# A change to a kernel

A Trainium2 kernel in raw Bass. Each change is traced through the code before it is run; then its result is given, and at the end why.

## The inputs

From the reference program:

~~~python
D_MODEL = 2048
BATCH = 1
SEQ = 256
DEPTH = 1
MEM_LEN = 256
HEAD_DIM = 128
D_MIX = D_MODEL
N_MOBA_HEADS = D_MIX // 2 // HEAD_DIM
MOBA_WIDTH = N_MOBA_HEADS * HEAD_DIM
N_MEM_HEADS = 4
MEM_WIDTH = N_MEM_HEADS * HEAD_DIM
POOL_WIDTH = D_MIX - MOBA_WIDTH - MEM_WIDTH
POOL_WINDOWS = (2, 4, 8, 16)
N_POOL_GROUPS = len(POOL_WINDOWS)
POOL_GROUP_DIM = POOL_WIDTH // N_POOL_GROUPS
MOBA_BLOCK = 256
MOBA_TOPK = 3
QUERY_CHUNK = 32
EPS = 1e-6
IN_SIZES = (MOBA_WIDTH, MOBA_WIDTH, MOBA_WIDTH, MOBA_WIDTH,
            POOL_WIDTH, POOL_WIDTH,
            MEM_WIDTH, MEM_WIDTH)
D_IN = sum(IN_SIZES)
IN_OFFSETS = [int(o) for o in np.cumsum(IN_SIZES)[:-1]]
kernel_name = "hybrid_moba_pool_memory_layer"
_drawn_inputs = setup_inputs
def setup_inputs(seed: int = 0) -> dict:
    key = jax.random.key(seed)
    ks = jax.random.split(key, 11)
    f32 = jnp.float32
    x = jax.random.normal(ks[0], (BATCH, SEQ, D_MODEL), f32)
    mem = jax.random.normal(ks[1], (BATCH, MEM_LEN, D_MODEL), f32)
    norm_g = 1.0 + 0.02 * jax.random.normal(ks[2], (DEPTH, D_MODEL), f32)
    mem_norm_g = 1.0 + 0.02 * jax.random.normal(ks[3], (DEPTH, D_MODEL), f32)
    w_in = jax.random.normal(ks[4], (DEPTH, D_MODEL, D_IN), f32) * D_MODEL ** -0.5
    w_mem_kv = jax.random.normal(ks[5], (DEPTH, D_MODEL, 2 * MEM_WIDTH), f32) * D_MODEL ** -0.5
    w_pool = jax.random.normal(ks[6], (DEPTH, N_POOL_GROUPS, POOL_GROUP_DIM, POOL_GROUP_DIM), f32) * POOL_GROUP_DIM ** -0.5
    pool_scale = 1.0 + 0.1 * jax.random.normal(ks[7], (DEPTH, POOL_WIDTH), f32)
    w_out = jax.random.normal(ks[8], (DEPTH, D_MIX, D_MODEL), f32) * D_MIX ** -0.5
    final_norm_g = 1.0 + 0.02 * jax.random.normal(ks[9], (D_MODEL,), f32)
    return {"x": x, "mem": mem, "norm_g": norm_g, "mem_norm_g": mem_norm_g,
            "w_in": w_in, "w_mem_kv": w_mem_kv, "w_pool": w_pool,
            "pool_scale": pool_scale, "w_out": w_out, "final_norm_g": final_norm_g}
def setup_inputs(seed=0):
    import zlib
    import numpy as np
    out = dict(_drawn_inputs(seed))
    spreads = {}
    factors = {'norm_g': 7.001, 'mem_norm_g': 8.0, 'final_norm_g': 2.789}
    for name, (base, spread) in spreads.items():
        noise = np.random.default_rng([zlib.crc32(name.encode()), seed]).standard_normal(out[name].shape)
        drawn = base * np.exp(spread * noise) if base else spread * noise
        out[name] = __import__('jax').numpy.asarray(drawn.astype(out[name].dtype))
    for name, factor in factors.items():
        out[name] = (out[name] * factor).astype(out[name].dtype)
    return out
~~~

## The kernel

This version passes the check below. Parts that the changes do not touch are left out, as marked.

~~~python
from contextlib import ExitStack
import concourse.bass as bass
from concourse import mybir
F32 = mybir.dt.float32
F32R = mybir.dt.float32r
ALU = mybir.AluOpType
ACT = mybir.ActivationFunctionType
AX = mybir.AxisListType
P = 128
D = 2048
S = 256
M = 256
HD = 128
KT = D // P
COLS = 512
NF = COLS // P
TH = S // P
EPS = 1e-6
SCALE = HD ** -0.5
WINDOWS = (2, 4, 8, 16)
PAD = WINDOWS[-1] // 2
MASKED = -3.0e35
TPP = 2
PPG = KT // TPP
MC = TPP * P
RAW = 8
HALVED = 3
HIGH_FIRST = 6
MEM_CHUNKS = (1, 2, 4, 6, 8, 10, 12)
SPLIT = 4
(MK, MV, Q0, Q1, K0, K1, V0, V1, U, GA0, GA1, GP, QM, GM, OUT0) = range(15)
GROUPS = OUT0 + D // COLS
LAST = GROUPS - 1
OUT1, OUT2 = OUT0 + 1, OUT0 + 2
(M2, M3, M6, N5, M4, M1, N7) = range(GROUPS, GROUPS + 7)
BLOCKS = 2
def pair_units(one, two):
    return ((N5, 0), (M2, 0), (N5, 1), (M2, 1), (one, 4), (M3, 0), (one, 5), (M1, 0), (M3, 1), (one, 6), (M1, 1),
            (M6, 0), (one, 7), (M4, 0), (M4, 1), (M6, 1), (two, 4), (N7, 0), (two, 5), (two, 6), (N7, 1), (two, 7))
def pair_loads(one, two):
    return ((M2, 0), (M2, 1), (one, 4), (M3, 0), (one, 5), (M3, 1), (M6, 0), (M6, 1), (one, 6), (one, 7),
            (two, 4), (two, 5), (two, 6), (two, 7))
PAIRS = ((K0, K1), (V0, V1), (OUT1, OUT2))
KP, VP, OP = range(len(PAIRS))
PAIR_UNITS = tuple(pair_units(*p) for p in PAIRS)
PAIR_LOADS = tuple(pair_loads(*p) for p in PAIRS)
LOADS = PAIR_LOADS[OP] + tuple((LAST, a) for a in range(PPG))
IN_PAIR = len(PAIR_UNITS[KP])
EXTRA = 2 * (IN_PAIR - 2 * PPG)
FEWER = 2 * (2 * PPG - len(PAIR_LOADS[KP]))
K_PAIR = K0 * PPG
V_PAIR = K_PAIR + IN_PAIR
V_END = V_PAIR + IN_PAIR
PAIR = OUT1 * PPG + EXTRA
LAST_UNIT = PAIR + IN_PAIR
UNITS = LAST_UNIT + PPG
BEGIN = (K_PAIR, V_PAIR, PAIR)
OUT_PIECE = OUT1 * PPG - FEWER
FIRST_PIECE = (K_PAIR, K_PAIR + len(PAIR_LOADS[KP]), OUT_PIECE)
F6, F7 = 1, 2
SUM_STEPS = {BEGIN[q] + step: (q, f, i) for q in range(len(PAIRS))
             for step, f, i in ((2, F6, 0), (4, F6, 1), (6, F7, 0), (9, F7, 1))}
SNAPS = {(M2, 1): 0, (N5, 1): 1, (M1, 1): 2, (M4, 1): 3}
SNAPS_ORDER = (1, 0, 2, 3)
X_SUM_STEPS = {Q0 * PPG + 2: 0, Q0 * PPG + 3: 1, Q0 * PPG + 4: 2, Q0 * PPG + 5: 3}
BANK = {K0: 0, K1: 2, V0: 4, V1: 6, OUT0: 0, OUT1: 4, OUT2: 6, LAST: 0}
TOKENS_ON_ROWS = (MV, K0, K1, V0, V1)
CAUSAL_JOBS = {U: 0, GA0: 1}
MEM_JOB = GM
JOBS = (U, GA0, GM)
FACTOR = {Q0: SCALE, Q1: SCALE, QM: SCALE, GA0: 0.5, GA1: 0.5, GP: 0.5, GM: 0.5}
BRANCHES = (U, GA0, GP, GM)
MEM_ROWS = V_PAIR + 16
SQUARE_STEPS = {16: (0,), 17: (1,), 18: (2,), 19: (3,),
                V_END + 2: (4,), V_END + 3: (5,), V_END + 4: (6,), V_END + 5: (7,)}
IN_COLUMN = {Q0: 0, Q1: 1, K0: 2, K1: 3, V0: 4, V1: 5, GA0: 6, GA1: 7, U: 8, GP: 9, QM: 10, GM: 11}
X_FIRST = PPG + 2
X_GAIN, POOL_SCALE = 0, KT
X_MEAN, MEM_MEAN = 20, V_END + 6
SPREAD_WRITE, SPREAD_READ = {V_PAIR + 8: 0, V_END + PPG: 1}, {V_PAIR + 18: 0, V_END + PPG + 5: 1}
K_TWO, K_TURNED, K_COPIED = V_PAIR + 6, V_PAIR + 9, V_PAIR + 11
GATES = (GA0, GA1, GP, GM)
LAST_PARTS = (slice(0, COLS // 2), slice(COLS // 2, COLS))
STORED = (slice(0, COLS), slice(COLS, D - COLS))
def build(nc, x, mem, x_t, mem_head, columns, w_in, w_mem_kv, w_pool, w_out, final_g, out):
    with ExitStack() as ctx:
        def sb(name, shape, dt=F32, stack=ctx):
            return stack.enter_context(nc.sbuf_tensor(name, shape, dt))
        def sem(name):
            return ctx.enter_context(nc.semaphore(name))
# ... lines 91 to 94 left out
        early = ExitStack()
        xT = sb("xT", [P, KT, 2, S], F32R, early)
        early.close()
        early = ExitStack()
        f567 = sb("f567", [P, BLOCKS, 3, TPP, COLS], F32, early)
        early.close()
        w_end = sb("w_end", [P, SPLIT, 2, TPP, COLS], F32R)
        early = ExitStack()
        mem_raw = sb("mem_raw", [P, KT + KT * S], F32, early)
        x_t_raw = sb("x_t_raw", [P, KT, S], F32, early)
        early.close()
        early = ExitStack()
        sb("y_of_branches", [P, (KT - NF) * 2 * S], F32, early)
        u_pad = sb("u_pad", [P, NF, PAD + S], F32, early)
        early.close()
        early = ExitStack()
        mem_rows = sb("mem_rows", [P, TH, D], F32, early)
        early.close()
        early = ExitStack()
        x_f4 = sb("x_f4", [P, BLOCKS, TPP, COLS], F32, early)
        x_f567 = sb("x_f567", [P, BLOCKS, 3, TPP, COLS], F32, early)
        early.close()
        yT = sb("yT", [P, KT, 2, S], F32R)
        sb("past_yT", [P, 8 * KT])
        early = ExitStack()
        memT = sb("memT", [P, KT, 2, S], F32R, early)
        early.close()
        early = ExitStack()
        qT = sb("qT", [P, 2 * NF, S], F32, early)
        stage = ExitStack()
# ... lines 125 to 128 left out
        early = ExitStack()
# ... lines 130 to 134 left out
        early = ExitStack()
        qmT = sb("qmT", [P, NF, S], F32, early)
        early.close()
        early = ExitStack()
# ... lines 139 to 141 left out
        early = ExitStack()
# ... lines 143 to 146 left out
        early = ExitStack()
        mkT = sb("mkT", [P, NF, S], F32, early)
        mv = sb("mv", [P, TH, COLS], F32, early)
        early.close()
        early = ExitStack()
        mk_lo = sb("mk_lo", [P, NF, S], F32R, early)
        mv_lo = sb("mv_lo", [P, TH, COLS], F32R, early)
        early.close()
        fg = sb("fg", [P, D])
        early = ExitStack()
        rows = sb("rows", [P, TH, D], F32, early)
        early.close()
        early = ExitStack()
        probs = sb("probs", [P, NF, 2 * S], F32, early)
        probsT = sb("probsT", [P, NF, 2 * S], F32, early)
        early.close()
        early = ExitStack()
        sum_a = sb("sum_a", [P, NF, PAD + S], F32, early)
        sum_b = sb("sum_b", [P, NF, PAD + S], F32, early)
        early.close()
        early = ExitStack()
        xs_hi = sb("xs_hi", [P, BLOCKS, 4, TPP, P], F32R, early)
        xs_lo = sb("xs_lo", [P, BLOCKS, 4, TPP, P], F32R, early)
        early.close()
        early = ExitStack()
        f4 = sb("f4", [P, BLOCKS, TPP, COLS], F32, early)
        early.close()
        early = ExitStack()
# ... lines 175 to 177 left out
        early = ExitStack()
        s_lo = sb("s_lo", [P, BLOCKS, 4, TPP, P], F32R, early)
        early.close()
        mem_probsT_hi = sb("mem_probsT_hi", [P, NF, 2 * S], F32R)
        early = ExitStack()
        snap = sb("snap", [P, len(SNAPS), COLS], F32, early)
        early.close()
        early = ExitStack()
# ... lines 186 to 188 left out
        early = ExitStack()
# ... lines 190 to 212 left out
        rstd_rows = nc.dram_tensor("rstd_rows", (2, TH, P), F32, kind="Internal").ap()
        ps = ctx.enter_context(nc.psum_tensor("ps", [P, 8, 512], F32))
# ... lines 215 to 225 left out
        lo_done = sem("lo_done")
# ... lines 227 to 247 left out
        evacuated = sem("evacuated")
# ... lines 249 to 253 left out
        probsT_ready = sem("probsT_ready")
        mk_hi_done = sem("mk_hi_done")
        mk_split = sem("mk_split")
        mv_hi_done = sem("mv_hi_done")
        mv_split = sem("mv_split")
        qm_hi_done = sem("qm_hi_done")
        qm_split = sem("qm_split")
        mem_probsT_split = sem("mem_probsT_split")
        pv_done = sem("pv_done")
        att_ready = sem("att_ready")
        u_ready = sem("u_ready")
        pads_zero = sem("pads_zero")
        pooled_ready = sem("pooled_ready")
        mixed = sem("mixed")
        gate_tanh = sem("gate_tanh")
        gate_att = sem("gate_att")
        y_ready = sem("y_ready")
        y_hi = sem("y_hi")
        y_lo = sem("y_lo")
        summed = sem("summed")
        sq_done = sem("sq_done")
        weighted = sem("weighted")
        half_used = sem("half_used")
        ms2_ready = sem("ms2_ready")
        rstd2_ready = sem("rstd2_ready")
        end_weighted = sem("end_weighted")
# ... lines 280 to 300 left out
        def mem_columns(i):
            return slice(KT + MEM_CHUNKS[i] * S, KT + (*MEM_CHUNKS, KT)[i + 1] * S)
        def mem_t(kt):
            return mem_raw[:, KT + kt * S:KT + (kt + 1) * S]
        def bank0(g):
            return BANK.get(g, 4 * (g % 2))
        def in_pair(n):
            return K_PAIR <= n < V_END or PAIR <= n < LAST_UNIT
        def pair_of(n):
            return KP if n < V_PAIR else VP if n < PAIR else OP
        def unit(n):
            if in_pair(n):
                return PAIR_UNITS[pair_of(n)][n - BEGIN[pair_of(n)]]
            if n < PAIR:
                return divmod(n if n < K_PAIR else n - EXTRA, PPG)
            return LAST, n - LAST_UNIT
        def unit_in(q, g, a):
            return LAST_UNIT + a if g == LAST else BEGIN[q] + PAIR_UNITS[q].index((g, a))
        def piece_of(n):
            if in_pair(n):
                q = pair_of(n)
                return FIRST_PIECE[q] + PAIR_LOADS[q].index(unit(n)) if unit(n) in PAIR_LOADS[q] else None
            if n < PAIR:
                return n if n < K_PAIR else n - EXTRA - FEWER
            return OUT_PIECE + LOADS.index(unit(n))
        def slot(p):
            return w_raw[:, p % RAW]
        def whole_of(n):
            if piece_of(n) is not None:
                return slot(piece_of(n))
            g, i = unit(n)
            sums4, sums567 = ((x_f4, x_f567), (v_f4, x_f567), (f4, f567))[pair_of(n)]
            return sums4[:, i] if g == N5 else sums567[:, i, {M4: 0, M1: F6, N7: F7}[g]]
        def sums_done(q, f, i):
            return list(SUM_STEPS.values()).index((q, f, i)) + 1
        def snaps_done(q, s):
            return len(SNAPS) * q + SNAPS_ORDER.index(s) + 1
        def halves_of(n):
            if LAST_UNIT <= n < LAST_UNIT + SPLIT:
                return w_end[:, n % SPLIT, 0], w_end[:, n % SPLIT, 1]
            return w_hi[:, n % SPLIT], w_lo[:, n % SPLIT]
        def pieces_to_split(n):
            ahead = n - (LAST_UNIT - SPLIT)
            if ahead < 0:
                return range(n + SPLIT, n + SPLIT + 1)
            return range(min(n + SPLIT + ahead, UNITS), min(n + SPLIT + ahead + 2, UNITS))
# ... lines 347 to 349 left out
            def mem_slices(i):
                sp.dma_start(mem_raw[:, mem_columns(i)], mem_head[:, mem_columns(i)]).then_inc(mem_landed[i], 16)
            def first_half(a):
                sp.dma_start(w_raw[:, a, 0], kv_dram[0, a, :, 0]).then_inc(first_landed[a], 16)
            def second_half(a):
                sp.dma_start(w_raw[:, a, 1], kv_dram[0, a, :, 1]).then_inc(landed[a], 16)
# ... lines 356 to 374 left out
            def slot_free(q, g, a):
                sp.wait_ge(lo_done, unit_in(q, g, a) + 1)
                if g == M6:
                    sp.wait_ge(f67_done, sums_done(q, F6, a))
                if g == M3:
                    sp.wait_ge(f67_done, sums_done(q, F7, a))
            def load(p, dram, col, a):
                sp.dma_start(slot(p), dram[col, a]).then_inc(landed[p % RAW], 16)
            def pair_load(q, p, dram, g, a):
                one, two = PAIRS[q]
                g, a = {M2: (two, 2 * a), M3: (two, 2 * a + 1), M6: (one, 2 * a + 1)}.get(g, (g, a))
                load(p, dram, g - OUT0 if q == OP else IN_COLUMN[g], a)
            def first_of_sums(q, f, dst, dram, column):
                for i in range(BLOCKS):
                    sp.dma_start(dst[:, i], dram[column, 2 * i]).then_inc((f4_landed, f5_landed)[f][q][i], 16)
# ... lines 390 to 466 left out
            def rstd_of(i):
                pool.wait_ge(ms_ready, i + 1)
                pool.tensor_tensor(rstd_in[:, i], ms_in[:, i], power[:, :], ALU.pow).then_inc(rstd_ready, 1)
            def add_f4(q, dst, dram, column):
                for k in range(BLOCKS):
                    pool.wait_ge(f4_landed[q][k], 16)
                    pool.dma_start(dst[:, k], dram[column, 2 * k], accum_op=ALU.add).then_inc(f4_summed[q][k], 16)
            def add_f5(q, dst, dram, column):
                for k in range(BLOCKS):
                    pool.wait_ge(f5_landed[q][k], 16)
                    pool.dma_start(dst[:, k, 0], dram[column, 2 * k + 1], accum_op=ALU.add).then_inc(f5_summed[q][k], 16)
# ... lines 478 to 487 left out
            def block_sums(i):
                s1, s2, s3, s4 = (s_raw[:, i, j] for j in range(4))
                a11, a21 = gate[:, 0:TPP, 0:P], gate[:, 0:TPP, P:S]
                a12, a22 = gate[:, TPP:NF, 0:P], gate[:, TPP:NF, P:S]
                pool.wait_ge(y_ready, i + 1)
                pool.tensor_tensor(s1, a21, a22, ALU.subtract).then_inc(s_step, 1)
                pool.tensor_tensor(s3, a11, a21, ALU.subtract).then_inc(s_step, 1)
                pool.wait_ge(s_step, 3 * i + 1)
                pool.tensor_tensor(s2, s1, a11, ALU.subtract).then_inc(s_step, 1)
                pool.wait_ge(s_step, 3 * i + 3)
                pool.tensor_tensor(s4, a12, s2, ALU.add).then_inc(s_summed, 1)
# ... lines 499 to 522 left out
        def _(pe):
# ... lines 524 to 556 left out
            def rows_are_tokens(n, stationary, halves=range(TH), last=KT - 1):
                hi, lo = halves_of(n)
                g, a = unit(n)
                for t in range(TPP):
                    kt = a * TPP + t
                    for h in halves:
                        acc = ps[:, bank0(g) + h, :]
                        tok = slice(h * P, (h + 1) * P)
                        pe.matmul(acc, stationary[:, kt, 0, tok], hi[:, t, :], start=(kt == 0), stop=False)
                        pe.matmul(acc, stationary[:, kt, 0, tok], lo[:, t, :], start=False, stop=False)
                        m = pe.matmul(acc, stationary[:, kt, 1, tok], hi[:, t, :], start=False, stop=(kt == last))
                return m
# ... lines 569 to 605 left out
            def last_slices(n, h):
                hi, lo = halves_of(n)
                tok = slice(h * P, (h + 1) * P)
                for i, part in enumerate(LAST_PARTS):
                    acc = ps[:, bank0(LAST) + TH + i, part]
                    for t in range(TPP):
                        kt = (PPG - 1) * TPP + t
                        done = (kt == KT - 1)
                        pe.matmul(acc, yT[:, kt, 0, tok], hi[:, t, part], start=(t == 0), stop=False)
                        pe.matmul(acc, yT[:, kt, 0, tok], lo[:, t, part], start=False, stop=False)
                        m = pe.matmul(acc, yT[:, kt, 1, tok], hi[:, t, part], start=False, stop=done)
                    m.then_inc(half_used, 1)
# ... lines 618 to 635 left out
            def turn_probs(g, pair):
                pe.wait_ge(probs_ready, 2 * JOBS.index(g) + pair + 1)
                for f in range(2 * pair, 2 * pair + 2):
                    b = bank0(g + 1) + f
                    if g == MEM_JOB:
                        for h in range(TH):
                            for k in range(TH):
                                m = pe.transpose(ps[:, b, k * S + h * P:k * S + (h + 1) * P],
                                                 probs_end[:, f, h * M + k * P:h * M + (k + 1) * P], ident[:, :])
                    else:
                        for c in range(3):
                            m = pe.transpose(ps[:, b, c * P:(c + 1) * P], probs[:, f, c * P:(c + 1) * P], ident[:, :])
                m.then_inc(probs_turned, 1)
            def weigh_values(g, pair):
                pe.wait_ge(probsT_ready, 2 * JOBS.index(g) + pair + 1)
                if g == MEM_JOB:
                    pe.wait_ge(mv_split, 1)
                    pe.wait_ge(mem_probsT_split, pair + 1)
                for f in range(2 * pair, 2 * pair + 2):
                    b = bank0(g + 1) + f
                    if g == MEM_JOB:
                        acc = ps[:, b, 0:S]
                        own = slice(f * HD, (f + 1) * HD)
                        for k in range(TH):
                            keys = slice(k * S, (k + 1) * S)
                            pe.matmul(acc, mv_hi[:, k, own], mem_probsT_hi[:, f, keys], start=(k == 0), stop=False)
                            pe.matmul(acc, mv_hi[:, k, own], mem_probsT_lo[:, f, keys], start=False, stop=False)
                            m = pe.matmul(acc, mv_lo[:, k, own], mem_probsT_hi[:, f, keys], start=False, stop=(k == 1))
                    else:
                        c = (NF * CAUSAL_JOBS[g] + f) * HD
                        pe.matmul(ps[:, b, 0:S], v[:, 0, c:c + HD], probsT[:, f, 0:S], start=True, stop=False)
                        m = pe.matmul(ps[:, b, P:S], v[:, 1, c:c + HD], probsT[:, f, S:S + P],
                                      start=False, stop=True)
                m.then_inc(pv_done, 1)
            def turn_keys():
                pe.wait_ge(evacuated, K1 + 1)
                for f in range(2 * NF):
                    for h in range(TH):
                        c = (f % 2) * S + h * P
                        m = pe.transpose(ps[:, bank0(K0) + f // 2, c:c + P], k_tok[:, h, f * HD:(f + 1) * HD], ident[:, :])
                m.then_inc(k_turned, 1)
            def keep_warm(count, bank):
                for i in range(count):
                    pe.matmul(ps[:, bank, 0:P], ones[:, :], ones[:, :], start=True, stop=True)
            def unit_of_pair(n):
# ... lines 681 to 690 left out
                if (g, a) == (PAIRS[q][1], 4):
                    pe.wait_ge(snapped, snaps_done(q, SNAPS[M4, 1]))
                pe.wait_ge(lo_done, n + 1)
                (pair_piece if g < GROUPS else block_product)(n).then_inc(piece_used, 1)
            pe.wait_ge(ones_ready, 1)
            keep_warm(11, 7)
            for n in range(PAIR):
                g, a = unit(n)
                if n == K_PAIR:
                    pe.wait_ge(evacuated, Q0 + 1)
                if n == V_PAIR:
                    pe.wait_ge(evacuated, Q1 + 1)
                if in_pair(n):
                    unit_of_pair(n)
# ... lines 705 to 707 left out
                if a == 0 and g >= 2:
                    pe.wait_ge(evacuated, g - 1)
                if a == 0 and g == U:
                    pe.wait_ge(kT_ready, 2)
                if a == 0 and g - 1 in BRANCHES:
                    pe.wait_ge(att_ready, 2 * (BRANCHES.index(g - 1) + 1))
                if n < HIGH_FIRST:
                    high_parts_first(n)
# ... lines 716 to 720 left out
                if g == OUT0 and a % 2 == 0:
                    pe.wait_ge(y_lo, a // 2 + 1)
                pe.wait_ge(lo_done, n + 1)
                if g == OUT0:
                    rows_are_tokens(n, yT).then_inc(piece_used, 1)
# ... lines 726 to 729 left out
                if g in JOBS:
                    if a == int(g == MEM_JOB):
                        pe.wait_ge(evacuated, g)
                        scores(g, 0)
                        scores(g, 1)
# ... lines 735 to 740 left out
                if g == GP and a == 5:
# ... lines 742 to 745 left out
                    m.then_inc(mixed, 1)
            pe.wait_ge(evacuated, OUT0)
            for n in range(PAIR, LAST_UNIT):
                unit_of_pair(n)
            pe.wait_ge(summed, 1)
            for n in range(LAST_UNIT, UNITS):
                pe.wait_ge(lo_done, n + 1)
                m = rows_are_tokens(n, yT, range(0, 1))
            m.then_inc(half_used, 1)
# ... lines 755 to 759 left out
        def _(act):
            def split_hi(n):
                if SPLIT <= n < LAST_UNIT:
                    act.wait_ge(piece_used, n - SPLIT + 1)
                elif n == LAST_UNIT:
                    act.wait_ge(lo_done, LAST_UNIT)
                elif n >= LAST_UNIT + SPLIT:
                    act.wait_ge(piece_used, n - 2 * SPLIT + 1)
# ... lines 768 to 775 left out
                else:
                    act.wait_ge(f67_done, sums_done(pair_of(n), F6 if g == M1 else F7, i))
                act.activation(halves_of(n)[0], whole_of(n), ACT.Copy).then_inc(hi_done, 1)
            def split_first_hi(n, t):
                if t == 0:
                    act.wait_ge(first_landed[n], 16)
                    act.activation(w_hi[:, n, 0], w_raw[:, n, 0], ACT.Copy).then_inc(first_hi, 1)
                else:
                    act.wait_ge(landed[n], 16)
                    act.activation(w_hi[:, n, 1], w_raw[:, n, 1], ACT.Copy).then_inc(hi_done, 1)
            def square_rows(k):
                i, h, c = k // 4, k // 2 % 2, k % 2
                act.wait_ge(rows_landed[k // 2], 16)
                part = (rows, mem_rows)[i][:, h, c * D // 2:(c + 1) * D // 2]
                act.activation(part, part, ACT.Square, accum_out=ssq_in[:, i, h, c:c + 1]).then_inc(squared, 1)
            def mem_to_hi(kts):
                for kt in kts:
                    if kt == 0:
                        act.wait_ge(mem_first_landed, 16)
                    elif kt in MEM_CHUNKS:
                        act.wait_ge(mem_landed[MEM_CHUNKS.index(kt)], 16)
                    act.activation(memT[:, kt, 0], mem_t(kt), ACT.Copy,
                                   scale=mem_raw[:, kt:kt + 1]).then_inc(mem_hi, 1)
            def x_to_hi(b):
                act.wait_ge(x_landed[b], 16)
                for kt in (2 * b, 2 * b + 1):
                    m = act.activation(xT[:, kt, 0], x_t_raw[:, kt], ACT.Copy,
                                       scale=cols[:, X_GAIN + kt:X_GAIN + kt + 1])
                m.then_inc(x_hi, 1)
# ... lines 805 to 808 left out
                    act.wait_ge(rstd_ready, 1)
                for f in range(2 * pair, 2 * pair + 2):
                    for h in range(TH):
                        c, w = (h * M, M) if g == MEM_JOB else (h * P, P + h * P)
                        dst = probs_end if g == MEM_JOB else probs
                        m = act.activation(dst[:, f, c:c + w], ps[:, bank0(g + 1) + f, c:c + w], ACT.Exp,
                                           scale=rstd_in[:, 0, h:h + 1],
                                           bias=nmax[:, f, h:h + 1], accum_out=sums[:, f, h:h + 1])
                m.then_inc(exp_done, 1)
            def copy_probsT(g, pair):
                j = 2 * JOBS.index(g) + pair
                act.wait_ge(probs_turned, j + 1)
                w = 2 * S if g == MEM_JOB else S + P
                b = bank0(g + 1) + 2 * pair
                dst = (mem_probsT_hi if g == MEM_JOB else probsT)[:, 2 * pair:2 * pair + 2]
                act.activation(dst[:, :, 0:w], ps[:, b:b + 2, 0:w], ACT.Copy).then_inc(probsT_ready, 1)
            def copy_att(g, pair):
                j = JOBS.index(g)
                act.wait_ge(pv_done, 2 * j + pair + 1)
                if g == MEM_JOB:
                    act.wait_ge(y_ready, 2)
                b = bank0(g + 1) + 2 * pair
                act.activation(att[:, min(j, 1), 2 * pair:2 * pair + 2], ps[:, b:b + 2, 0:S],
                               ACT.Copy).then_inc(att_ready, 1)
            def square_sum(h, c, i):
                if sq_count[0]:
                    act.wait_ge(sq_done, sq_count[0])
                act.activation(squares[:, 0:c.stop - c.start], x_res[:, h, c], ACT.Square, scale=D ** -0.5,
                               accum_out=ssq[:, h, i:i + 1]).then_inc(sq_done, 1)
                sq_count[0] += 1
            def squares_of(g):
                c = (g - OUT0) * COLS
                act.wait_ge(summed, g - OUT0 + 1)
                for h in range(TH):
                    square_sum(h, slice(c, c + COLS), g - OUT0)
            def spread(n):
                if n in SPREAD_WRITE:
                    i = SPREAD_WRITE[n]
                    act.wait_ge(rstd_ready, i + 1)
                    for h in range(TH):
                        act.dma_start(rstd_rows[i, h].rearrange("(p a) -> p a", a=1), rstd_in[:, i, h:h + 1]
                                      ).then_inc(rstd_written[i], 16)
                if n in SPREAD_READ:
                    i = SPREAD_READ[n]
                    act.wait_ge(rstd_written[i], 16 * TH)
                    act.dma_start((x_rstd, mem_rstd)[i][:, 0, :], rstd_rows[i].rearrange("(a h) p -> a (h p)", a=1)
                                  .partition_broadcast(P)).then_inc(rstd_spread[i], 16)
# ... lines 856 to 864 left out
            for n in range(PAIR):
                g, a = unit(n)
                if in_pair(n):
# ... lines 868 to 881 left out
                    if n == MEM_ROWS:
                        act.wait_ge(lo_done, unit_in(VP, M4, 0) + 1)
                        act.wait_ge(f67_done, sums_done(VP, F7, 0))
                        for h in range(TH):
                            act.dma_start(mem_rows[:, h], mem_dram[h]).then_inc(rows_landed[TH + h], 16)
                    if n == K_COPIED:
                        act.wait_ge(k_turned, 1)
                        act.wait_ge(f67_done, sums_done(VP, F6, BLOCKS - 1))
                        for j in range(2):
                            act.activation(kT[:, NF * j:NF * (j + 1), :].rearrange("p (b f) s -> p b (f s)", b=2),
                                           ps[:, bank0(K0) + 2 * j:bank0(K0) + 2 * j + 2, :], ACT.Copy).then_inc(kT_ready, 1)
                    continue
                if a == PPG - 1 and g < OUT0 and g not in TOKENS_ON_ROWS:
                    act.wait_ge(piece_used, n + 1)
                    if g >= 1:
                        act.wait_ge(evacuated, g)
                    if g - 1 in GATES:
                        act.wait_ge(y_ready, GATES.index(g - 1) + 1)
                    act.activation(part_b[:, :, :], ps[:, bank0(g):bank0(g) + NF, S:2 * S], ACT.Copy,
                                   scale=FACTOR.get(g, 1.0)).then_inc(part_b_ready, 1)
# ... lines 902 to 905 left out
                if g == MEM_JOB and a == 0:
                    act.wait_ge(evacuated, QM + 1)
                    act.activation(qm_hi[:, :, :], qmT[:, :, :], ACT.Copy).then_inc(qm_hi_done, 1)
                for m in pieces_to_split(n):
                    split_hi(m)
                for k in SQUARE_STEPS.get(n, ()):
                    square_rows(k)
                if n == PPG:
                    for h in range(TH):
                        act.dma_start(rows[:, h], x_dram[h]).then_inc(rows_landed[h], 16)
                if n == X_FIRST:
                    act.wait_ge(cols_landed, 16)
                if X_FIRST <= n < X_FIRST + PPG:
                    x_to_hi(n - X_FIRST)
                spread(n)
                if g == GP and a == 1:
                    act.wait_ge(mk_scaled, 1)
                    act.activation(mk_hi[:, :, :], mkT[:, :, :], ACT.Copy).then_inc(mk_hi_done, 1)
                if g == GP and a == 3:
                    act.wait_ge(mv_scaled, 1)
                    act.activation(mv_hi[:, :, :], mv[:, :, :], ACT.Copy).then_inc(mv_hi_done, 1)
                if g in JOBS:
                    if a == int(g == MEM_JOB):
                        exps(g, 0)
                        exps(g, 1)
                    if a == 4 + int(g == GA0):
                        copy_probsT(g, 0)
                        copy_probsT(g, 1)
                    if a == 6:
                        copy_att(g, 0)
                        copy_att(g, 1)
                if g == OUT0 and a == 0:
                    act.wait_ge(pv_done, 6)
                    for h in range(TH):
                        act.dma_start(x_res[:, h], x_dram[h]).then_inc(res_landed, 16)
# ... lines 941 to 948 left out
                if g in GATES and a == PPG - 1:
                    act.wait_ge(evacuated, g + 1)
                    act.activation(part_b[:, :, :], gate[:, :, :], ACT.Tanh).then_inc(gate_tanh, 1)
                if g - 1 in GATES:
                    i = GATES.index(g - 1)
                    if a == 1:
                        act.wait_ge(y_ready, i + 1)
                        act.activation(yT[:, NF * i:NF * (i + 1), 0], gate[:, :, :], ACT.Copy).then_inc(y_hi, 1)
                if n == Q0 * PPG + 6:
                    act.wait_ge(x_summed, 1)
                    act.activation(xs_hi[:, :, :, :, :], s_raw[:, :, :, :, :], ACT.Copy).then_inc(s_hi_done, 1)
                if g == OUT0 and a == 3:
                    act.wait_ge(s_summed, BLOCKS)
                    act.activation(s_hi[:, :, :, :, :], s_raw[:, :, :, :, :], ACT.Copy).then_inc(s_hi_done, 1)
            act.wait_ge(gate_att, len(GATES))
            for n in range(PAIR, UNITS):
                if unit(n) in SNAPS:
                    bank = bank0(OUT1) if unit(n)[0] == N5 else bank0(OUT2) + 1
                    act.wait_ge(piece_used, n + 1)
                    act.activation(snap[:, SNAPS[unit(n)]], ps[:, bank, :], ACT.Copy).then_inc(snapped, 1)
                for m in pieces_to_split(n):
                    split_hi(m)
# ... lines 971 to 978 left out
            for h in range(TH):
# ... lines 980 to 987 left out
                act.wait_ge(rstd2_ready, h + 1)
                act.activation(end_scaled[:, h], end_scaled[:, h], ACT.Copy, scale=rstd[:, h:h + 1]).then_inc(finished_act, 1)
                act.wait_ge(finished_act, h + 1)
                act.dma_start(out_dram[h, :, end], end_scaled[:, h]).then_inc(stored, 16)
        @block.vector
        def _(dve):
            steps = [0]
            def settle(ins):
                steps[0] += 1
                ins.then_inc(dve_self, 1)
                dve.wait_ge(dve_self, steps[0])
            def split_lo(n):
                hi, lo = halves_of(n)
                dve.wait_ge(hi_done, n + 1)
                dve.tensor_tensor(lo, whole_of(n), hi.bitcast(F32), ALU.subtract).then_inc(lo_done, 1)
            def weight_sum(q, f, i):
                p = piece_of(unit_in(q, M6 if f == F6 else M3, i))
                sums4, sums567 = ((x_f4, x_f567), (v_f4, x_f567), (f4, f567))[q]
                dve.wait_ge(landed[p % RAW], 16 * (p // RAW + 1))
                if f == F6:
                    dve.wait_ge(f4_summed[q][i], 16)
                else:
                    dve.wait_ge(f67_done, sums_done(q, F6, i))
                dve.tensor_tensor(sums567[:, i, f], sums4[:, i] if f == F6 else sums567[:, i, F6], slot(p), ALU.add
                                  ).then_inc(f67_done, 1)
            def x_sum(j):
                def part(s, k, h):
                    return xT[:, 0:BLOCKS * NF, k, h * P:(h + 1) * P].bitcast(F32).rearrange(
                        "p (i s t) c -> p i s t c", i=BLOCKS, s=2)[:, :, s]
# ... lines 1017 to 1031 left out
            def split_sums(lo, hi):
                dve.tensor_tensor(lo[:, :, :, :, :], s_raw[:, :, :, :, :], hi[:, :, :, :, :].bitcast(F32),
                                  ALU.subtract).then_inc(s_split, 1)
            def first_of_pair(qp, dst, scales):
                first = slice(0, COLS)
                one, two = PAIRS[qp]
                dve.wait_ge(snapped, snaps_done(qp, SNAPS[M4, 1]))
                settle(dve.tensor_tensor(dst[:, 1, first], dst[:, 1, first],
                                         gate[:, 0:TPP, :].rearrange("p f s -> p (f s)"), ALU.subtract))
                dve.wait_ge(piece_used, unit_in(qp, M6, 1) + 1)
                for h, op in ((0, ALU.subtract), (1, ALU.add)):
                    m = dve.scalar_tensor_tensor(out=dst[:, h, first], in0=ps[:, bank0(one) + h, :], scalar=scales[h],
                                                 in1=dst[:, h, first], op0=ALU.mult, op1=op)
                m.then_inc(evacuated, 1)
            def second_of_pair(qp, dst, scales):
                second = slice(COLS, 2 * COLS)
                one, two = PAIRS[qp]
                dve.wait_ge(piece_used, BEGIN[qp] + IN_PAIR)
                dve.scalar_tensor_tensor(out=dst[:, 0, second], in0=ps[:, bank0(two), :], scalar=scales[0],
                                         in1=dst[:, 0, second], op0=ALU.mult, op1=ALU.add)
                dve.tensor_scalar(dst[:, 1, second], ps[:, bank0(two) + 1, :], scales[1], None, ALU.mult
                                  ).then_inc(evacuated, 1)
# ... lines 1054 to 1056 left out
            def combine(h, g, s, op):
                c = (g - OUT0) * COLS
                dve.wait_ge(snapped, snaps_done(OP, s))
                dve.tensor_tensor(x_res[:, h, c:c + COLS], x_res[:, h, c:c + COLS], snap[:, s], op).then_inc(combined, 1)
            def add_products(g):
                c = (g - OUT0) * COLS
                dve.tensor_tensor(x_res[:, :, c:c + COLS], ps[:, bank0(g):bank0(g) + TH, :],
                                  x_res[:, :, c:c + COLS], ALU.add).then_inc(summed, 1)
            def mean_square(i):
                dve.wait_ge(squared, 4 * i + 4)
                settle(dve.tensor_reduce(ms_in[:, i], ssq_in[:, i], AX.X, ALU.add))
                dve.tensor_scalar(ms_in[:, i], ms_in[:, i], 1.0 / D, EPS, ALU.mult, ALU.add).then_inc(ms_ready, 1)
            def split_first_lo(n, t):
                if t == 0:
                    dve.wait_ge(first_hi, n + 1)
                    dve.tensor_tensor(w_lo[:, n, 0], w_raw[:, n, 0], w_hi[:, n, 0].bitcast(F32), ALU.subtract
                                      ).then_inc(first_lo, 1)
                else:
                    dve.wait_ge(hi_done, n + 1)
                    dve.tensor_tensor(w_lo[:, n, 1], w_raw[:, n, 1], w_hi[:, n, 1].bitcast(F32), ALU.subtract
                                      ).then_inc(lo_done, 1)
            def mem_to_lo(kts):
                for kt in kts:
                    dve.wait_ge(mem_hi, kt + 1)
                    dve.scalar_tensor_tensor(out=memT[:, kt, 1], in0=mem_t(kt),
                                             scalar=mem_raw[:, kt:kt + 1],
                                             in1=memT[:, kt, 0].bitcast(F32),
                                             op0=ALU.mult, op1=ALU.subtract).then_inc(mem_lo, 1)
            def x_to_lo(b):
                dve.wait_ge(x_hi, b + 1)
                for kt in (2 * b, 2 * b + 1):
                    m = dve.scalar_tensor_tensor(out=xT[:, kt, 1], in0=x_t_raw[:, kt],
                                                 scalar=cols[:, X_GAIN + kt:X_GAIN + kt + 1],
                                                 in1=xT[:, kt, 0].bitcast(F32), op0=ALU.mult, op1=ALU.subtract)
                m.then_inc(x_lo, 1)
            def evacuate(g):
                if g == MV:
                    dve.tensor_copy(mv[:, :, :], ps[:, bank0(g):bank0(g) + TH, :]).then_inc(evacuated, 1)
                    return
                dst = {MK: mkT, QM: qmT, Q0: qT[:, 0:NF], Q1: qT[:, NF:],
                       U: u_pad[:, :, PAD:]}.get(g, gate)
                dve.wait_ge(part_b_ready, sum(i not in TOKENS_ON_ROWS for i in range(g + 1)))
                if g in GATES and g != GA0:
                    dve.wait_ge(y_lo, GATES.index(g))
                    dve.wait_ge(s_summed, min(GATES.index(g), BLOCKS))
                hi_part = ps[:, bank0(g):bank0(g) + NF, 0:S]
                m = dve.scalar_tensor_tensor(out=dst[:, :, :], in0=hi_part, scalar=FACTOR.get(g, 1.0),
                                             in1=part_b[:, :, :], op0=ALU.mult, op1=ALU.add)
                if g == U:
                    m.then_inc(evacuated, 1)
                    dve.wait_ge(evacuated, U + 1)
                    dve.wait_ge(rstd_spread[0], 16)
                    dve.tensor_tensor(dst[:, :, :], dst[:, :, :], x_rstd[:, :, :].to_broadcast([P, NF, S]), ALU.mult
                                      ).then_inc(u_ready, 1)
                    return
                if g not in (MK, Q0, Q1, QM):
                    dve.wait_ge(rstd_spread[0], 16)
                    settle(m)
                    m = dve.tensor_tensor(dst[:, :, :], dst[:, :, :], x_rstd[:, :, :].to_broadcast([P, NF, S]), ALU.mult)
                m.then_inc(evacuated, 1)
            def scale_max(own):
                dve.tensor_tensor(nmax[:, own, :], nmax[:, own, :], rstd_in[:, 0:1, :].to_broadcast([P, 2, TH]),
                                  ALU.mult).then_inc(max_ready, 1)
            def mask_and_max(g, pair):
                j = 2 * JOBS.index(g) + pair
                dve.wait_ge(scores_ready, j + 1)
                b = bank0(g + 1) + 2 * pair
                own = slice(2 * pair, 2 * pair + 2)
                if g == MEM_JOB:
                    settle(dve.tensor_reduce(nmax[:, own, :], ps[:, b:b + 2, :].rearrange("p f (h k) -> p f h k", h=TH),
                                             AX.X, ALU.max, negate=True))
                    scale_max(own)
                    return
                diag = ps[:, b:b + 2, :].rearrange("p f (h k) -> p f h k", h=TH)[:, :, :, 0:P]
                settle(dve.tensor_tensor(diag, diag, mask[:, :].rearrange("p (f h k) -> p f h k", f=1, h=1)
                                         .to_broadcast([P, 2, TH, P]), ALU.add))
                dve.tensor_reduce(nmax[:, own, 0:1], ps[:, b:b + 2, 0:P], AX.X, ALU.max, negate=True)
                settle(dve.tensor_reduce(nmax[:, own, 1:2], ps[:, b:b + 2, P:P + S], AX.X, ALU.max, negate=True))
                scale_max(own)
            def normalise(g, pair):
                j = 2 * JOBS.index(g) + pair
                dve.wait_ge(exp_done, j + 1)
                own = slice(2 * pair, 2 * pair + 2)
                settle(dve.reciprocal(rsum[:, own, :], sums[:, own, :]))
                for h in range(TH):
                    c, w = (h * M, M) if g == MEM_JOB else (h * P, P + h * P)
                    part = (probs_end if g == MEM_JOB else probs)[:, own, c:c + w]
                    m = dve.tensor_tensor(part, part, rsum[:, own, h:h + 1].to_broadcast([P, 2, w]), ALU.mult)
                m.then_inc(probs_ready, 1)
            def low(lo, whole, hi):
                return dve.tensor_tensor(lo[:, :, :], whole[:, :, :], hi[:, :, :].bitcast(F32), ALU.subtract)
            def turned_lo(pair):
                dve.wait_ge(probsT_ready, 2 * JOBS.index(MEM_JOB) + pair + 1)
                own = slice(2 * pair, 2 * pair + 2)
                b = bank0(MEM_JOB + 1) + 2 * pair
                dve.tensor_tensor(mem_probsT_lo[:, own], ps[:, b:b + 2, :], mem_probsT_hi[:, own].bitcast(F32),
                                  ALU.subtract).then_inc(mem_probsT_split, 1)
            def window_sums():
                dve.wait_ge(u_ready, 1)
                dve.wait_ge(pads_zero, 3)
                dve.wait_ge(consts_ready, 3 + NF)
                src = u_pad
                for i in range(NF):
                    dst, sh = (sum_a, sum_b)[i % 2], 1 << i
                    settle(dve.tensor_tensor(dst[:, i:, PAD:], src[:, i:, PAD:], src[:, i:, PAD - sh:PAD - sh + S],
                                             ALU.add))
                    src = dst
            def window_means(own):
                for i in own:
                    w = WINDOWS[i]
                    total = (sum_a, sum_b)[i % 2]
                    first = slice(PAD, PAD + WINDOWS[-1])
                    rest = slice(PAD + WINDOWS[-1], PAD + S)
                    settle(dve.tensor_tensor(total[:, i, first], total[:, i, first], inv_cnt[:, i, :], ALU.mult))
                    settle(dve.tensor_tensor(u_pad[:, i, first], total[:, i, first], u_pad[:, i, first], ALU.subtract))
                    dve.scalar_tensor_tensor(out=u_pad[:, i, rest], in0=total[:, i, rest], scalar=1.0 / w,
                                             in1=u_pad[:, i, rest], op0=ALU.mult, op1=ALU.subtract
                                             ).then_inc(pooled_ready, 1)
# ... lines 1175 to 1180 left out
            for n in range(PAIR):
# ... lines 1182 to 1228 left out
                if g == GP and a == 2:
                    dve.wait_ge(mk_hi_done, 1)
                    low(mk_lo, mkT, mk_hi).then_inc(mk_split, 1)
                if g == GP and a == 4:
                    dve.wait_ge(mv_hi_done, 1)
                    low(mv_lo, mv, mv_hi).then_inc(mv_split, 1)
                if g in JOBS:
                    if a == int(g == MEM_JOB):
                        mask_and_max(g, 0)
                        mask_and_max(g, 1)
                if g in CAUSAL_JOBS and a in (1, 2):
                    normalise(g, a - 1)
                if g == MEM_JOB and a == 4:
                    turned_lo(0)
                    turned_lo(1)
                if g == GA1 and a == 3:
                    window_means((0, 1))
                if g == GA1 and a == 4:
                    window_means((2, 3))
                if g - 1 in GATES:
                    i = GATES.index(g - 1)
                    if a == 1:
                        dve.wait_ge(gate_att, i + 1)
                        dve.scalar_tensor_tensor(out=gate[:, :, :], in0=part_b[:, :, :], scalar=1.0, in1=gate[:, :, :],
                                                 op0=ALU.add, op1=ALU.mult).then_inc(y_ready, 1)
                    if a == 2:
                        dve.wait_ge(y_hi, i + 1)
                        own = slice(NF * i, NF * (i + 1))
                        dve.tensor_tensor(yT[:, own, 1], gate[:, :, :], yT[:, own, 0].bitcast(F32),
                                          ALU.subtract).then_inc(y_lo, 1)
                if n in X_SUM_STEPS:
                    x_sum(X_SUM_STEPS[n])
# ... lines 1261 to 1263 left out
                if g == OUT0 and a == 3:
                    dve.wait_ge(s_hi_done, 2)
                    dve.wait_ge(pv_done, 2 * len(JOBS))
                    split_sums(s_lo, s_hi)
                if n in SUM_STEPS:
# ... lines 1269 to 1273 left out
            for n in range(PAIR, UNITS):
# ... lines 1275 to 1284 left out
                if n == PAIR + 16:
                    dve.wait_ge(combined, 1)
                    combine(1, OUT1, 3, ALU.subtract)
                    dve.wait_ge(piece_used, unit_in(OP, M6, 1) + 1)
                    dve.wait_ge(combined, 4)
                    add_products(OUT1)
# ... lines 1291 to 1296 left out
            def add_last(h, bank, part):
                c = slice(end.start + part.start, end.start + part.stop)
                dve.tensor_tensor(x_res[:, h, c], ps[:, bank, part], x_res[:, h, c], ALU.add).then_inc(summed, 1)
            def weigh_last(h, part):
                c = slice(end.start + part.start, end.start + part.stop)
                return dve.tensor_tensor(end_scaled[:, h, part], x_res[:, h, c], fg[:, c], ALU.mult)
# ... lines 1303 to 1333 left out
def kernel(**inputs):
# ... lines 1335 to 1338 left out
    def turned(a):
        return a[0].T.reshape(KT, P, S).transpose(1, 0, 2)
    def pieces(w):
        return w[0].reshape(PPG, TPP, P, -1, COLS).transpose(3, 0, 2, 1, 4)
    def column(a):
        return a[0].reshape(-1, P).T
# ... lines 1345 to 1358 left out
    for name, a in laid_out.items():
        a = _np.ascontiguousarray(a)
        arrays[f"in_{name}"] = a
        args.append(nc.dram_tensor(f"in_{name}", a.shape, _mybir.dt.from_np(a.dtype), kind="ExternalInput").ap())
    args.append(nc.dram_tensor("out_0", (1, S, D), F32, kind="ExternalOutput").ap())
# ... lines 1364 to 1367 left out
~~~

## The check

Each version is built for the chip and then run in the instruction-level simulator with its race detector on. The run must end, and the outputs must be finite and agree with the reference within bounds. A version can fail by a data race, a semaphore race, a deadlock, NaN or inf, wrong values, a read of memory that it has not written, or a refusal by the build. The simulator fills memory that was never written with NaN and refuses most reads of bytes that still belong to an earlier tile. The race detector takes semaphore waits and drains, with what follows from them, as order. Queue order serves between TensorE's matmuls and transposes, except in the row-tile case below; on another engine it does not order a compute instruction's write after an earlier compute instruction's read, whatever the distance. It also counts as data races, when nothing orders them, two engines on one PSUM bank and 32-partition quadrant, reads included; two matmuls from different row tiles of one tiling mode into one bank and quadrant; and two Pool instructions in which different Q7 cores both read or both write the same 16 partitions, the cores being counted from each operand's start partition. A wait on an engine's compute instruction covers its earlier compute instructions. Most reads of SBUF or PSUM bytes last written under another tensor's name are refused, padding included.

## Change 1, to the kernel above

~~~diff
--- before.py
+++ after.py
@@ -106,9 +106,12 @@
         early = ExitStack()
         sb("y_of_branches", [P, (KT - NF) * 2 * S], F32, early)
         u_pad = sb("u_pad", [P, NF, PAD + S], F32, early)
+        first_keys_lo = sb("first_keys_lo", [P, NF, S], F32R, early)
         early.close()
         early = ExitStack()
         mem_rows = sb("mem_rows", [P, TH, D], F32, early)
+        v_hi = sb("v_hi", [P, 2 * COLS], F32R, early)
+        v_lo = sb("v_lo", [P, 2 * COLS], F32R, early)
         early.close()
         early = ExitStack()
         x_f4 = sb("x_f4", [P, BLOCKS, TPP, COLS], F32, early)
@@ -158,7 +161,8 @@
         early.close()
         early = ExitStack()
         probs = sb("probs", [P, NF, 2 * S], F32, early)
-        probsT = sb("probsT", [P, NF, 2 * S], F32, early)
+        first_keys_hi = sb("first_keys_hi", [P, NF, S], F32R, early)
+        second_keys = sb("second_keys", [P, NF, P], F32, early)
         early.close()
         early = ExitStack()
         sum_a = sb("sum_a", [P, NF, PAD + S], F32, early)
@@ -264,6 +268,10 @@
         u_ready = sem("u_ready")
         pads_zero = sem("pads_zero")
         pooled_ready = sem("pooled_ready")
+        v_hi_done = sem("v_hi_done")
+        second_turned = sem("second_turned")
+        v_split = sem("v_split")
+        first_keys_split = sem("first_keys_split")
         mixed = sem("mixed")
         gate_tanh = sem("gate_tanh")
         gate_att = sem("gate_att")
@@ -651,6 +659,10 @@
                 if g == MEM_JOB:
                     pe.wait_ge(mv_split, 1)
                     pe.wait_ge(mem_probsT_split, pair + 1)
+                else:
+                    pe.wait_ge(v_split, 1)
+                    pe.wait_ge(first_keys_split, 2 * JOBS.index(g) + pair + 1)
+                    pe.wait_ge(second_turned, 2 * JOBS.index(g) + pair + 1)
                 for f in range(2 * pair, 2 * pair + 2):
                     b = bank0(g + 1) + f
                     if g == MEM_JOB:
@@ -663,9 +675,10 @@
                             m = pe.matmul(acc, mv_lo[:, k, own], mem_probsT_hi[:, f, keys], start=False, stop=(k == 1))
                     else:
                         c = (NF * CAUSAL_JOBS[g] + f) * HD
-                        pe.matmul(ps[:, b, 0:S], v[:, 0, c:c + HD], probsT[:, f, 0:S], start=True, stop=False)
-                        m = pe.matmul(ps[:, b, P:S], v[:, 1, c:c + HD], probsT[:, f, S:S + P],
-                                      start=False, stop=True)
+                        pe.matmul(ps[:, b, 0:S], v_hi[:, c:c + HD], first_keys_hi[:, f, :], start=True, stop=False)
+                        pe.matmul(ps[:, b, 0:S], v_hi[:, c:c + HD], first_keys_lo[:, f, :], start=False, stop=False)
+                        pe.matmul(ps[:, b, 0:S], v_lo[:, c:c + HD], first_keys_hi[:, f, :], start=False, stop=False)
+                        m = pe.matmul(ps[:, b, P:S], v[:, 1, c:c + HD], second_keys[:, f, :], start=False, stop=True)
                 m.then_inc(pv_done, 1)
             def turn_keys():
                 pe.wait_ge(evacuated, K1 + 1)
@@ -818,10 +831,15 @@
             def copy_probsT(g, pair):
                 j = 2 * JOBS.index(g) + pair
                 act.wait_ge(probs_turned, j + 1)
-                w = 2 * S if g == MEM_JOB else S + P
                 b = bank0(g + 1) + 2 * pair
-                dst = (mem_probsT_hi if g == MEM_JOB else probsT)[:, 2 * pair:2 * pair + 2]
-                act.activation(dst[:, :, 0:w], ps[:, b:b + 2, 0:w], ACT.Copy).then_inc(probsT_ready, 1)
+                own = slice(2 * pair, 2 * pair + 2)
+                if g == MEM_JOB:
+                    act.activation(mem_probsT_hi[:, own, :], ps[:, b:b + 2, :], ACT.Copy).then_inc(probsT_ready, 1)
+                    return
+                if j >= 2:
+                    act.wait_ge(pv_done, j - 1)
+                act.activation(first_keys_hi[:, own, :], ps[:, b:b + 2, 0:S], ACT.Copy).then_inc(probsT_ready, 1)
+                act.activation(second_keys[:, own, :], ps[:, b:b + 2, S:S + P], ACT.Copy).then_inc(second_turned, 1)
             def copy_att(g, pair):
                 j = JOBS.index(g)
                 act.wait_ge(pv_done, 2 * j + pair + 1)
@@ -921,6 +939,10 @@
                 if g == GP and a == 1:
                     act.wait_ge(mk_scaled, 1)
                     act.activation(mk_hi[:, :, :], mkT[:, :, :], ACT.Copy).then_inc(mk_hi_done, 1)
+                if g == U and a == 2:
+                    act.wait_ge(evacuated, V1 + 1)
+                    act.wait_ge(lo_done, unit_in(VP, N7, 1) + 1)
+                    act.activation(v_hi[:, :], v[:, 0, :], ACT.Copy).then_inc(v_hi_done, 1)
                 if g == GP and a == 3:
                     act.wait_ge(mv_scaled, 1)
                     act.activation(mv_hi[:, :, :], mv[:, :, :], ACT.Copy).then_inc(mv_hi_done, 1)
@@ -1151,6 +1173,16 @@
                 b = bank0(MEM_JOB + 1) + 2 * pair
                 dve.tensor_tensor(mem_probsT_lo[:, own], ps[:, b:b + 2, :], mem_probsT_hi[:, own].bitcast(F32),
                                   ALU.subtract).then_inc(mem_probsT_split, 1)
+            def first_keys_low(g, pair):
+                j = 2 * JOBS.index(g) + pair
+                dve.wait_ge(probsT_ready, j + 1)
+                dve.wait_ge(second_turned, j + 1)
+                if j >= 2:
+                    dve.wait_ge(pv_done, j - 1)
+                own = slice(2 * pair, 2 * pair + 2)
+                b = bank0(g + 1) + 2 * pair
+                dve.tensor_tensor(first_keys_lo[:, own, :], ps[:, b:b + 2, 0:S], first_keys_hi[:, own, :].bitcast(F32),
+                                  ALU.subtract).then_inc(first_keys_split, 1)
             def window_sums():
                 dve.wait_ge(u_ready, 1)
                 dve.wait_ge(pads_zero, 3)
@@ -1238,6 +1270,12 @@
                         mask_and_max(g, 1)
                 if g in CAUSAL_JOBS and a in (1, 2):
                     normalise(g, a - 1)
+                if g == U and a == 3:
+                    dve.wait_ge(v_hi_done, 1)
+                    dve.tensor_tensor(v_lo[:, :], v[:, 0, :], v_hi[:, :].bitcast(F32), ALU.subtract).then_inc(v_split, 1)
+                if g in CAUSAL_JOBS and a == 4 + int(g == GA0):
+                    first_keys_low(g, 0)
+                    first_keys_low(g, 1)
                 if g == MEM_JOB and a == 4:
                     turned_lo(0)
                     turned_lo(1)
~~~

### Trace

1. The diff, in order.
- `first_keys_lo` [P,4,256] F32R is placed after `u_pad`. `v_hi` and `v_lo` [P,1024] F32R are placed after `mem_rows`.
- `probsT` (8192 bytes) becomes `first_keys_hi` (4096) plus `second_keys` (2048).
- Four semaphores are added: `v_hi_done`, `second_turned`, `v_split`, `first_keys_split`.
- `weigh_values` gains three waits for causal jobs. Its first-keys product becomes three F32R matmuls, and the second-keys product stays F32.
- `copy_probsT` splits into two ACT copies, with a `pv_done` wait for j >= 2.
- ACT gains the `v_hi` copy at U, a == 2.
- DVE gains `first_keys_low`, called at U a == 4 and GA0 a == 5, and `v_lo` at U a == 3.

2. Addresses from the base B shared with `yT`. The spacer is 12*512*4 = 24576 bytes. `u_pad` is 4*264*4 = 4224 and ends at 28800. `first_keys_lo` covers 28800..32896. `yT` ends at 32768 and `past_yT` at 33280, so the new tensor stays below `memT` and the tensors that follow. `mem_rows` is 0..16384, `v_hi` 16384..20480, `v_lo` 20480..24576. They meet neither `mem_rows` nor `u_pad`, which are live near them.

3. Who held those bytes earlier? `x_f567` starts at 8192, 12288 bytes per block. `v_hi` lies exactly on block 0, part 2 (N7,0). `v_lo` lies on block 1, part 0 (M4,1). `first_keys_lo` lies on block 1, part 2 (N7,1). In the V pair the units are (M4,1) at 14, (N7,0) at 17 and (N7,1) at 20. ACT waits `lo_done, unit_in(VP, N7, 1) + 1` before writing `v_hi`, which covers all three low splits; each low split waited on `hi_done`, which covers ACT's reads and the sums behind them.

4. Does DVE write `v_lo` over bytes that DVE itself read, with only queue order between? It waits `v_hi_done, 1`, which follows the `lo_done` wait above, so (M4,1) is complete. `first_keys_lo` is written after `probsT_ready`, from a later ACT instruction, so the same chain holds. `x_t_raw` (16448..32832) was last read around step 17 by ACT and DVE, long before these waits.

5. Is `yT` written over live halves? `v_hi` and `v_lo` are kt 8..11, written for GP during QM. ACT passed `copy_att(GA0, 1)` with `pv_done` >= 4 first, and that count includes every PE read of the value halves. DVE's read of `v_hi` precedes `v_split`, which PE awaited. DVE's low part waits `y_hi`. `first_keys_lo` is kt 14..15, written for GM at OUT0, later still.

6. The other region, from base R after `fg`. `probs` is 0..8192, `first_keys_hi` 8192..12288, `second_keys` 12288..14336, inside the old 16384. Earlier holders are `rows` and `xs_lo`. `xs_lo` was read by PE, and ACT's wait on `probs_turned` covers those matmuls. `rows` was squared on ACT, then `squared` led to the mean, the reciprocal root and the score scaling that DVE and ACT awaited.

7. `sum_b` is 4224..8448, so its last 256 bytes meet the head of `first_keys_hi`, including a new DVE reader. The call of `window_sums` is in left-out lines. Its sums also lie on `probs`, and are read only at GA1 a == 3 and 4, so it belongs after GA0's turn. Those 256 bytes were `probsT` bytes read by PE, so an order after those reads was already required. PE's product now follows `first_keys_split`, so any such order covers DVE's read too. The zero pads of `sum_b` end at 7424, below the new tensors.

8. Source of `v_hi`: is `v[:, 0, :]` complete? `evacuated, V1 + 1` is 8, the increment on the last instruction of the V pair's `second_of_pair`. PE already waits `evacuated, g` = 8 at U a == 0 for scores, so the count arrives before ACT's step 2. All 1024 columns are written to `v_hi` and then `v_lo`.

9. Semaphore values. `probsT_ready`: U 1,2; GA0 3,4; GM 5,6, one increment per call as before. `second_turned` and `first_keys_split` run 1..4 and `2 * JOBS.index(g) + pair + 1` gives 1,2,3,4. Each is incremented by one engine. GM returns early and uses neither.

10. Reuse between jobs. j=2 waits `pv_done` >= 1, j=3 waits >= 2, on ACT and on DVE. Pair 0's product in U covers PE's reads of both halves and `second_keys`; it waited `first_keys_split` 1, so DVE's read of `first_keys_hi` is also over.

11. PSUM. U's job uses banks 4..7, GA0's uses 0..3. ACT copies bank pair b and raises `second_turned`; DVE waits for it before reading `ps[:, b:b + 2, 0:S]`. Meanwhile ACT moves to b+2. PE overwrites only after `first_keys_split`. No two engines share a bank unordered.

12. Deadlock? ACT at step n splits piece n+4, waiting `piece_used` n+1, so its copy at GA0 a == 5 needs unit 5 finished. If PE weighed after unit 4, it would hang; but PE already waited `probsT_ready` from this same ACT step, so the left-out call sits at or after unit 5. DVE's call is in the same step number, and its pieces ahead need only ACT's same step. For U the numbers are ACT 2, DVE 3, ACT and DVE 4, which is monotone. DVE's `pv_done` for j=2 and j=3 comes from U, finished before ACT's `copy_att` at U a == 6.

13. Arithmetic. Bank columns 0:256 hold the first keys for both query halves, 256:384 the second keys for half 1. hi*hi, hi*lo and lo*hi sum into 0:S; the fourth matmul adds into P:S. The first has `start=True` and the rest False, as the Trainium skill's PSUM page requires for one group. Each matmul has one dtype for both operands; the F32 one adds to an fp32 accumulator. The lost lo*lo term is negligible.

14. Operand legality. `first_keys_low` has one PSUM and one SBUF input, all at partition 0. The ACT outputs are SBUF, [P,2,256] and [P,2,128], matching their sources. GM's copy of 512 columns is unchanged.

15. Weighing. No fault was found. The riskiest access is `v_lo` and `first_keys_lo` over the block sums, closed by `act.wait_ge(lo_done, unit_in(VP, N7, 1) + 1)` carried on through `v_hi_done`. The remaining doubt is in the unseen call positions and tensors. The forecast is that the check passes.

Verdict before the run: it passes the check (chance of passing: 86 in 100).

### Result

The version passed the check. It also gave the right result on a Trainium2 chip.

## Why change 1 passed

A near version failed with a data race:

~~~text
PsumBankConflict: PSUM bank conflict (core 0): DVE READ(ps) and the earlier Activation READ(ps) both use PSUM bank 4, partitions 0-31, and nothing orders them: the earlier instruction is Activation instruction #162 and engine DVE is only synchronized with Activation instructions through #161.
Prior Instruction I-3388 : ACT Activation out=[dt.float32@second_keys_set:[[512, 128], [1, 256]]] in=[dt.float32@ps_set+2304:[[4096, 128], [512, 2], [1, 128]], 0, 1, 0] func=ActivationFunctionType.Copy  update:S[second_turned]++1
[cut]
~~~

From that version to this one:

~~~diff
--- before.py
+++ after.py
@@ -1177,4 +1177,5 @@
                 j = 2 * JOBS.index(g) + pair
                 dve.wait_ge(probsT_ready, j + 1)
+                dve.wait_ge(second_turned, j + 1)
                 if j >= 2:
                     dve.wait_ge(pv_done, j - 1)
~~~

The tightest place is PSUM bank 4. U's `bank0(g + 1)` is 4, and pair 0 uses banks 4 and 5. In `copy_probsT` ACT reads the pair twice: columns 0:256 into `first_keys_hi`, raising `probsT_ready`, then columns 256:384 into `second_keys`, raising `second_turned`. In `first_keys_low` DVE then reads columns 0:256 of the same banks. The columns are disjoint from the second copy's, but the bank and quadrants are shared.

The first count covers only the first copy. The passing version also has `dve.wait_ge(second_turned, j + 1)`, so both ACT reads end before DVE starts.

The near version lacks exactly that line. Its message names the pair: the DVE read and Activation instruction #162, whose output is `second_keys_set` and whose input is `ps_set+2304`, that is 4 * 512 + 256. DVE was ordered only through #161, the instruction before it, matching the `first_keys_hi` copy.

The deciding rule is that two engines may not be in one bank and 32-partition quadrant together, reads included. The message reports it, and the Trainium skill's page on PSUM says the same, measuring ScalarE-read against VectorE-read as a hardware error. The near version on a chip: not run. The passing version gave the right result there.

The trace in hindsight. Step 11 decided it: ACT "raises `second_turned`; DVE waits for it before reading", the very line the near version lacks. Step 15 ranked the reuse of the block-sum bytes as riskier; the near failure shows that the bank wait was also load-bearing. Step 7 inferred where `window_sums` is called, and step 12 where `weigh_values` is called; both rest on left-out lines. The pass settles these doubts for the simulator, and the chip run adds a right result there.

To carry over. When one PSUM evacuation is split into two copies with separate semaphores, check that another engine reading the same bank and quadrants waits for the later copy too, even if its columns and data come only from the first.
